# A change to a kernel

A Trainium2 kernel in raw Bass. Each change is traced through the code before it is run; then its result is given, and at the end why.

## The inputs

From the reference program:

~~~python
D_MODEL = 2048
BATCH = 1
SEQ = 256
DEPTH = 2
N_MIXERS = 4
WIDTH = D_MODEL
EPS = 1e-6
CONV_WIDTH = 31
HG_HEAD_DIM = 128
HG_HEADS = WIDTH // HG_HEAD_DIM
HG_CHUNK = 64
DA_HEAD_DIM = 128
DA_HEADS = WIDTH // (2 * DA_HEAD_DIM)
DA_V_DIM = 2 * DA_HEAD_DIM
ROPE_THETA = 500000.0
ROPE_DIM = DA_HEAD_DIM // 4
Q_BLOCK = 128
FN_GROUPS = 8
FN_GROUP_DIM = WIDTH // FN_GROUPS
N_CONV = len(range(0, DEPTH, N_MIXERS))
N_HGRN = len(range(1, DEPTH, N_MIXERS))
N_DIFF = len(range(2, DEPTH, N_MIXERS))
N_FNET = len(range(3, DEPTH, N_MIXERS))
DEPTH_2 = 1
MEM_LEN = 256
NEG = -1e30
BIG = 1e30
NSA_HEADS = 8
NSA_KV_HEADS = 2
NSA_GROUP = NSA_HEADS // NSA_KV_HEADS
NSA_DK = 128
NSA_DV = 128
CMP_LEN = 32
CMP_STRIDE = 16
CMP_HIDDEN = 256
SEL_BLOCK = 64
SEL_TOP = 16
WINDOW = 512
NSA_QBLOCK = 64
GLA_HEADS = 4
GLA_DK = 128
GLA_DV = 256
GLA_GATE_RANK = 16
GLA_GATE_NORM = 16.0
GLA_CHUNK = 64
D_MIX = NSA_HEADS * NSA_DV + GLA_HEADS * GLA_DV
MEM_HEADS = 4
MEM_DH = 128
def setup_inputs(seed=0):
    out = dict(first_inputs(seed))
    for name, value in second_inputs(seed + 1).items():
        if name != "x":
            out[name + "_2"] = value
    return out
def setup_inputs(seed=0):
    import zlib
    import numpy as np
    out = dict(_drawn_inputs(seed))
    spreads = {}
    factors = {'conv_norm': 3.038,
     'conv_ln_g': 3.765,
     'conv_ln_b': 4.4,
     'hgrn_o_norm': 4.997,
     'b_nsa_gate_2': 3.002,
     'g_q_2': 3.324,
     'g_kc_2': 8.0,
     'g_ks_2': 6.338,
     'g_kw_2': 6.245,
     'g_nsa_out_2': 3.0,
     'b_gk_2': 4.192,
     'g_gla_out_2': 3.59,
     'g_cross_2': 8.0,
     'g_mem_2': 8.0,
     'g_cq_2': 8.0,
     'g_ck_2': 8.0,
     'g_ffn_2': 8.0}
    for name, (base, spread) in spreads.items():
        noise = np.random.default_rng([zlib.crc32(name.encode()), seed]).standard_normal(out[name].shape)
        drawn = base * np.exp(spread * noise) if base else spread * noise
        out[name] = jnp.asarray(drawn.astype(out[name].dtype))
    for name, factor in factors.items():
        out[name] = (out[name] * factor).astype(out[name].dtype)
    return out
~~~

## The kernel

This version passes the check below. Parts that the changes do not touch are left out, as marked.

~~~python
from contextlib import ExitStack
import concourse.bass as bass
from concourse import mybir
import numpy as np
import math
F32 = mybir.dt.float32
F32R = mybir.dt.float32r
ACT = mybir.ActivationFunctionType
ALU = mybir.AluOpType
AX_X = mybir.AxisListType.X
P = 128
T = 256
D = 2048
KT = D // P
GRP = 4
CW = KT * P
TAPS = 31
PAD = TAPS // 2
HEADS = 16
CH = 64
NCH = T // CH
# ... lines 22 to 29 left out
C_CONV = 0
C_CONVO = C_CONV + 3 * KT
C_HG = C_CONVO + KT
# ... lines 33 to 55 left out
V_NAMES = [("conv_norm", 16), ("dw", 16 * TAPS), ("dw_b", 16), ("ln_g", 16), ("ln_b", 16),
# ... lines 57 to 103 left out
class At:
    def __init__(self, a, b=0, i=0):
        self.a, self.b, self.i = a, b, i
    def __add__(self, n):
        return At(self.a + n, self.b, self.i)
    def __sub__(self, n):
        return At(self.a - n, self.b, self.i)
    def times(self, n):
        return At(self.a * n, self.b * n, self.i)
    def slot(self, m):
        assert self.b % m == 0 or isinstance(self.i, int)
        return (self.a + (self.b * self.i if isinstance(self.i, int) else 0)) % m
    def turn(self, m):
        if isinstance(self.i, int):
            return At((self.a + self.b * self.i) // m)
        return At(self.a // m, self.b // m, self.i)
    @property
    def v(self):
        if self.b == 0:
            return self.a
        return self.i * self.b + self.a
def wait(eng, sem, at):
    v = at.v if isinstance(at, At) else at
    if isinstance(v, int) and v <= 0:
        return
    eng.wait_ge(sem, v)
class Steps:
# ... lines 131 to 136 left out
    def wait(self, n):
        wait(self.eng, self.sem, At(self.base + n, self.per, self.i))
    def link(self, ins):
        self.wait(self.done(ins))
    def end(self):
        assert not self.per or self.n == self.per, (self.n, self.per)
def build(nc, x_in, mem_in, stream, vectors, constants, out):
    with ExitStack() as ctx:
# ... lines 145 to 178 left out
        CV = at("CV", [P, KT, T])
# ... lines 180 to 182 left out
        CA = at("CA", [P, 2, T])
        DW = at("DW", [P, 2, 4])
        SC = at("SC", [P, 2, T])
        MU = at("MU", [P, T])
        MM = at("MM", [P, T])
        VA = at("VA", [P, T])
        G = ctx.enter_context(nc.psum_tensor("G", [P, NG, 512], F32))
        A = [ctx.enter_context(nc.psum_tensor(f"A{n}", [P, 512], F32)) for n in range(6)]
        raw_ready = [sem(f"raw_ready{s}") for s in range(RING)]
        hi_ready = sem("hi_ready")
        lo_ready = sem("lo_ready")
# ... lines 194 to 210 left out
        def tile(buf, at):
            return buf[:, at.v if isinstance(at, At) else at, :]
        IDENT, ONES, EPSC = con("ident"), con("ones"), con("eps")
# ... lines 214 to 219 left out
        def split_lo(dve, c):
            if isinstance(c.v, int) and c.v >= C_END:
                return
            wait(dve, hi_ready, c + 1)
            nc.vector.tensor_tensor(LO[:, c.slot(RING), :], RAW[:, c.slot(RING), :],
                                    HI[:, c.slot(RING), :].bitcast(F32), ALU.subtract).then_inc(lo_ready, 1)
        def split_lo_pool(pool, c):
            wait(pool, hi_ready, c + 1)
            wait(pool, lo_ready, c)
            nc.gpsimd.tensor_tensor(LO[:, c.slot(RING), :], RAW[:, c.slot(RING), :],
                                    HI[:, c.slot(RING), :].bitcast(F32), ALU.subtract).then_inc(lo_ready, 1)
        def gemm(pe, c, r, kt=KT, operand=None):
            wait(pe, lo_ready, c + 1)
# ... lines 233 to 242 left out
        def gemm_two(pe, c, r, h):
            for g in range(KT // GRP):
                pe.wait_ge(h_ready, h + g + 1)
                for m in range(2):
                    if g == 0:
                        wait(pe, lo_ready, c + m + 1)
# ... lines 249 to 264 left out
        class Norm:
# ... lines 266 to 276 left out
            def root(self, act):
                act.wait_ge(n_ss, self.sq(KT))
                nc.scalar.activation(LR[:], A[self.bank][:, 0:T], ACT.Ln, bias=EPSC, scale=1.0 / D).then_inc(n_ln, 1)
                act.wait_ge(n_ln, self.roots() + 1)
                nc.scalar.activation(RR[:], LR[:], ACT.Exp, scale=-0.5).then_inc(n_rr, 1)
            def scale(self, dve, between=None):
                dve.wait_ge(n_rr, self.roots() + 1)
                wait(dve, mm_done, self.last + 1)
                for g in range(KT // GRP + 1):
                    if g < KT // GRP:
                        if g >= 2:
                            dve.wait_ge(h_ready, self.fill + g - 1)
                        for k in range(GRP):
                            ft = g * GRP + k
                            ins = nc.vector.scalar_tensor_tensor(
# ... lines 292 to 303 left out
        def lo_part(dve, hh, src, g, before=0):
            dve.wait_ge(hh, before + g + 1)
            nc.vector.tensor_tensor(HL[:, g * GRP:(g + 1) * GRP, :], src,
                                    HH[:, g * GRP:(g + 1) * GRP, :].bitcast(F32), ALU.subtract).then_inc(h_ready, 1)
# ... lines 308 to 310 left out
                wait(act, n_ss, n.sq(GRP * (g - 1)))
                nc.scalar.activation(HN[:, g % 2], X[:, g * GRP:(g + 1) * GRP, :], ACT.Square).then_inc(n_sq, GRP)
        def sums_first(pe, n):
            pe.wait_ge(s_x[0], 32)
            for ft in range(KT):
                pe.wait_ge(n_sq, n.sq(GRP * (ft // GRP + 1)))
                nc.tensor.matmul(A[n.bank][:, 0:T], ONES, HN[:, (ft // GRP) % 2, ft % GRP, :], start=(ft == 0),
                                 stop=(ft == KT - 1)).then_inc(n_ss, 1)
        class Project:
            def __init__(self, c0, r0, n, fill, kt=KT, operand=None, ready=0, aside=(None, None, None)):
                self.aside = aside
                self.c0, self.r0, self.n, self.fill, self.kt = c0, r0, n, fill, kt
                self.operand, self.ready = operand, ready
                self.ends = int(c0 + KT == C_END)
            def pe(self, pe):
                if self.operand:
                    pe.wait_ge(ff_lo, self.ready)
                def tiles(i, first):
                    for j in range(4):
                        if first and j < 2 and self.fill is not None:
                            if j == 0:
                                gemm_two(pe, At(self.c0), At(self.r0), self.fill)
                        else:
                            gemm(pe, At(self.c0 + j, 4, i), At(self.r0 + j, 4, i), self.kt, self.operand)
                        if first and j == 1 and self.aside[0]:
                            self.aside[0](pe)
                tiles(0, True)
                with pe.Fori(1, 4) as i:
                    tiles(i, False)
                if self.n:
                    n, mean = self.n, A[self.n.bank][:, 0:T]
                    pe.wait_ge(n_ss, n.sq(KT - 1))
                    nc.tensor.matmul(mean, ONES, LR[:], start=True, stop=False)
                    pe.wait_ge(n_sq, n.sq(KT))
                    nc.tensor.matmul(mean, ONES, SQ[:, (KT - 1) % 2, :], start=False, stop=True).then_inc(n_ss, 1)
            def act(self, act):
                def square(r, ft):
                    taken(act, r)
                    wait(act, n_ss, ft + self.n.sq(-1))
                    nc.scalar.activation(SQ[:, ft.slot(2), :], tile(X, ft), ACT.Square).then_inc(n_sq, 1)
                def tiles(i, first=False):
                    for j in range(4):
                        if first and j == 2 and self.aside[1]:
                            self.aside[1](act)
                        split_hi(act, At(self.c0 + j + 2, 4, i))
                        if self.n and not (first and j == 0):
                            square(At(self.r0 + j - 1, 4, i), At(j - 1, 4, i))
                tiles(0, True)
                with act.Fori(1, 4 - self.ends) as i:
                    tiles(i)
                if self.ends:
                    tiles(3)
                if self.n:
                    square(At(self.r0 + KT - 1), At(KT - 1))
            def dve(self, dve):
                def tiles(i, first=False):
                    for j in range(4):
                        if first and j == 2 and self.aside[2]:
                            self.aside[2](dve)
                        c, r, ft = At(self.c0 + j, 4, i), At(self.r0 + j, 4, i), At(j, 4, i)
                        split_lo(dve, c + 2)
                        wait(dve, mm_done, c + 1)
                        nc.vector.tensor_tensor(tile(X, ft), tile(X, ft), gres(r), ALU.add).then_inc(g_free[r.slot(NG)], 1)
                        if self.n and not (first and j == 0):
                            wait(dve, n_sq, ft + self.n.sq(0))
                            wait(dve, n_ss, ft + self.n.sq(-1))
                            nc.vector.tensor_tensor(LR[:], LR[:], SQ[:, (ft - 1).slot(2), :], ALU.add).then_inc(n_ss, 1)
                apart = int(self.n is not None)
                if apart:
                    nc.vector.memset(LR[:], 0.0).then_inc(n_zero, 1)
                    dve.wait_ge(n_zero, {1: 1, 2: 2, 4: 3}[self.n.n])
                    tiles(0, True)
                with dve.Fori(apart, 4 - self.ends) as i:
                    tiles(i)
                if self.ends:
                    tiles(3)
        cv_tap, cv_done, cv_sq, cv_sums, cv_ln, cv_rr, cv_mu, cv_t, cv_act, cv_hh, cv_pad, cv_tap0, cv_dw = (
            sem(f"cv_{s}") for s in ("tap", "done", "sq", "sums", "ln", "rr", "mu", "t", "act", "hh", "pad", "tap0", "dw"))
        norm_conv = Norm("conv_norm", H_CONV, -1, 5)
        norm_hg = Norm("hgrn_norm", H_HG, C_HG - 1, 5)
# ... lines 391 to 397 stand in the diff
                    for m in range(3):
                        n = 3 * j + m
                        if not (first and n < 2):
                            gemm(pe, At(C_CONV + n, 12, i), At(R_CONV + n, 12, i))
                        elif n == 0:
                            gemm_two(pe, At(C_CONV), At(R_CONV), H_CONV)
                    if not (first and j == 0):
                        conv_sums(pe, At(j - 1, 4, i))
            tiles(0, True)
            with pe.Fori(1, 4) as i:
                tiles(i, False)
            conv_sums(pe, At(KT - 1))
        def conv_sums(pe, ft):
            f = ft.v if isinstance(ft.v, int) else 1
# ... lines 412 to 418 stand in the diff
                wait(act, cv_done, ft + 1)
                wait(act, cv_sums, ft - 1)
                nc.scalar.activation(SC[:, ft.slot(2), :], tile(CV, ft), ACT.Square).then_inc(cv_sq, 1)
            def first_taps(ft, r):
                wait(act, cv_dw, ft + 1)
                taken(act, r + 1)
                wait(act, cv_done, ft - 1)
                for k in range(SUMS):
                    ins = nc.scalar.activation(tap_sum(ft, k), VP[:, ft.slot(2), k:k + T], ACT.Identity,
                                               bias=DW[:, ft.slot(2), SUMS:] if k == 0 else 0.0, scale=DW[:, ft.slot(2), k:k + 1])
                ins.then_inc(cv_tap0, 1)
            def tiles(i, peeled, last=False):
                for j in range(4):
                    ft, c, r = At(j, 4, i), At(C_CONV + 3 * j, 12, i), At(R_CONV + 3 * j, 12, i)
                    split_hi(act, c + 3)
                    wait(act, cv_tap0, ft - 1)
                    wait(act, mm_done, c + 1)
                    if not (peeled and j < 2):
                        taken(act, r - 5)
                    nc.scalar.activation(SG[:, ft.slot(2), :], gres(r), ACT.Sigmoid).then_inc(g_free[r.slot(NG)], 1)
                    first = ft.times(TAPS).v
                    first = slice(V_AT["dw"] + first, V_AT["dw"] + first + SUMS) if isinstance(first, int) else bass.ds(
                        first + V_AT["dw"], SUMS)
                    nc.scalar.activation(DW[:, ft.slot(2), 0:SUMS], VEC[:, first], ACT.Copy)
                    nc.scalar.activation(DW[:, ft.slot(2), SUMS:], vec("dw_b", ft), ACT.Copy).then_inc(cv_dw, 1)
                    split_hi(act, c + 4)
                    first_taps(ft, r)
                    if not (peeled and j == 0):
                        square(ft - 1)
                    if not (last and j == 3):
                        split_hi(act, c + 5)
                    wait(act, mm_done, c + 3)
                    nc.scalar.activation(tile(SZ, ft), gres(r + 2), ACT.Silu).then_inc(g_free[(r + 2).slot(NG)], 1)
            tiles(0, True)
            with act.Fori(1, 3) as i:
                tiles(i, False)
            tiles(3, False, True)
            square(At(KT - 1))
            act.wait_ge(cv_mu, 4)
            nc.scalar.activation(LR[:], VA[:], ACT.Ln, bias=EPSC).then_inc(cv_ln, 1)
            act.wait_ge(cv_ln, 1)
            nc.scalar.activation(RR[:], LR[:], ACT.Exp, scale=-0.5).then_inc(cv_rr, 1)
            for g in range(KT // GRP):
                for k in range(GRP):
                    ft = g * GRP + k
                    act.wait_ge(cv_t, 2 * g + 2)
                    ins = nc.scalar.activation(CV[:, ft, :], CV[:, ft, :], ACT.Silu, bias=vec("ln_b", ft), scale=vec("ln_g", ft))
                ins.then_inc(cv_act, 1)
                act.wait_ge(cv_pad, 3 + g)
                nc.scalar.activation(HH[:, g * GRP:(g + 1) * GRP, :], CV[:, g * GRP:(g + 1) * GRP, :], ACT.Copy).then_inc(cv_hh, 1)
        def conv_dve(dve):
            nc.vector.memset(VP[:, :, 0:PAD], 0.0).then_inc(cv_pad, 1)
            nc.vector.memset(VP[:, :, PAD + T:], 0.0).then_inc(cv_pad, 1)
            dve.wait_ge(cv_pad, 2)
# ... lines 473 to 479 stand in the diff
                    ft, c, r = At(j, 4, i), At(C_CONV + 3 * j, 12, i), At(R_CONV + 3 * j, 12, i)
                    accs = [tap_sum(ft, n) for n in range(SUMS)]
                    def taps(a, b):
                        for k in range(a, b):
# ... lines 484 to 501 stand in the diff
            dve.wait_ge(cv_sums, KT)
            nc.vector.tensor_scalar(MU[:], A[4][:, 0:T], 1.0 / D, None, ALU.mult).then_inc(cv_mu, 1)
# ... lines 504 to 510 stand in the diff
                return v.unsqueeze(1).broadcast_to([P, GRP, T])
            def group(g):
                return CV[:, g * GRP:(g + 1) * GRP, :]
            def centre(g):
                nc.vector.tensor_tensor(group(g), group(g), wide(MU[:]), ALU.subtract).then_inc(cv_t, 1)
            def normalise(g):
                dve.wait_ge(cv_t, 2 * g + 1)
                nc.vector.tensor_tensor(group(g), group(g), wide(RR[:]), ALU.mult).then_inc(cv_t, 1)
            def gated(g):
                dve.wait_ge(cv_act, g + 1)
                nc.vector.tensor_tensor(group(g), group(g), SZ[:, g * GRP:(g + 1) * GRP, :], ALU.mult).then_inc(cv_pad, 1)
            last = KT // GRP - 1
            centre(0)
            dve.wait_ge(cv_rr, 1)
            normalise(0)
            centre(1)
            for g in range(last + 1):
                if g < last:
                    normalise(g + 1)
                gated(g)
                if g + 2 <= last:
                    centre(g + 2)
                lo_part(dve, cv_hh, group(g), g)
        def conv_pool(pool):
# ... lines 535 to 540 stand in the diff
        OMN = at("OMN", [P, 2, HEADS])
        SA = at("SA", [P, 2, T])
        LF = at("LF", [P, 2, T])
        BC = at("BC", [P, 2, T])
        DB = at("DB", [P, 2, T])
        EQ = at("EQ", [P, 2, T])
        EK = at("EK", [P, 2, T])
        E2 = at("E2", [P, 2, NCH, 2])
        QC = at("QC", [P, T])
        QT = at("QT", [P, 2, T])
        KD = at("KD", [P, 2, T])
        VF = at("VF", [P, T])
        VT = at("VT", [P, 2, P])
        KX = at("KX", [P, 2, 2, P])
        SM = at("SM", [P, 2, 2, P])
        ST = at("ST", [P, 2, 3, P])
        SD = at("SD", [P, 2, P])
        SP_ = at("SP_", [P, 2, 3, P])
        SZH = at("SZH", [P, T])
        ZG = at("ZG", [P, T])
        OG = at("OG", [P, T])
        (hg_lb, hg_oml, hg_lf, hg_sc, hg_d, hg_exp, hg_qt, hg_kx, hg_vt, hg_tr, hg_s, hg_sm, hg_kv,
         hg_st, hg_stp, hg_o, hg_sq, hg_ss, hg_ln, hg_rr, hg_og, hg_y, hg_hh) = (
            sem(f"hg_{s}") for s in ("lb", "oml", "lf", "scan", "d", "exp", "qt", "kx", "vt", "tr", "s", "sm", "kv",
                                     "st", "stp", "o", "sq", "ss", "ln", "rr", "og", "y", "hh"))
        norm_mix = Norm("g_mix", H_MIX, C_MIXA - 1, 5)
        hgrn_out = Project(C_HGO, R_HGO, norm_mix, H_HGY)
        STEPS_ST = 15
        def order(d, s):
            return s if d == 0 else NCH - 1 - s
        def kv_product(d, s):
            n = {(0, 0): 0, (0, 2): 1, (1, 1): 2, (0, 1): 0, (1, 0): 1, (1, 2): 2}[d, s]
            return A[2 + order(d, s) % 2][:, n * P:(n + 1) * P]
        def mid(d):
            return CH // 2 - 1 if d == 0 else CH // 2
        def end(d):
            return CH - 1 if d == 0 else 0
        def head_chunk(h, m):
            return h.times(5) + (C_HG + m)
        def head_result(h, m):
            return h.times(5) + (R_HG + m)
        def hgrn_pe(pe):
            def kv(p):
                wait(pe, hg_kx, p + 1)
                wait(pe, hg_vt, p + 1)
                wait(pe, hg_st, p)
                for d in range(2):
                    for s in range(3):
                        c = order(d, s)
                        rows = slice((c % 2) * CH, (c % 2) * CH + CH)
                        mm = nc.tensor.matmul(kv_product(d, s), KX[rows, d, c // 2, :],
                                              VT[rows, c // 2, :], start=True, stop=True)
                mm.then_inc(hg_kv, 1)
            def output(p):
                wait(pe, hg_sm, p + 1)
                wait(pe, hg_st, p + 1)
                wait(pe, hg_og, p)
                for tt in range(2):
                    o = A[5][:, tt * P:(tt + 1) * P]
                    nc.tensor.matmul(o, VT[:, tt, :], SM[:, 0, tt, :], start=True, stop=False)
                    for d, s in [(d, s) for s in range(3) for d in range(2) if order(d, s + 1) // 2 == tt]:
                        c = order(d, s + 1)
                        nc.tensor.matmul(A[5][:, c * CH:(c + 1) * CH], SP_[:, d, s, :],
                                         QT[:, d, c * CH:(c + 1) * CH], start=False, stop=False)
                    mm = nc.tensor.matmul(o, VT[:, tt, :], SM[:, 1, tt, :], start=False, stop=True)
                mm.then_inc(hg_o, 1)
            def sums(p):
                wait(pe, hg_sq, p + 1)
                wait(pe, hg_vt, p + 1)
                nc.tensor.matmul(A[4][:, T:2 * T], ONES, SQ[:, 0, :], start=True, stop=True).then_inc(hg_ss, 1)
            def turn(h):
                taken(pe, head_result(h, 3))
                wait(pe, hg_ln, h)
                for tt in range(2):
                    nc.tensor.transpose(A[4][:, tt * P:(tt + 1) * P], VF[:, tt * P:(tt + 1) * P], IDENT)
                wait(pe, hg_qt, h + 1)
                wait(pe, hg_kx, h)
                for d in range(2):
                    for tt in range(2):
                        n = 2 * d + tt
# ... lines 621 to 653 left out
        def hgrn_act(act):
# ... lines 655 to 674 left out
            def head(h, p):
# ... lines 676 to 700 left out
                for d in range(2):
                    src = BC[:, d, :].rearrange("p (c n) -> p c n", c=NCH)[:, :, (mid(d), end(d))[d]::CH // 2]
                    ins = nc.scalar.activation(E2[:, d, :, :], src, ACT.Exp)
# ... lines 704 to 734 left out
        def hgrn_dve(dve):
# ... lines 736 to 748 left out
            def states(p, st):
# ... lines 750 to 754 left out
                for s in range(3):
# ... lines 756 to 764 left out
                    if s:
                        for d in range(2):
                            c = order(d, s)
                            st.wait(done[d])
                            done[d] = st.done(nc.vector.scalar_tensor_tensor(ST[:, d, s, :], kv_product(d, s),
                                                                             at_end[d][:, c:c + 1], SD[:, d, :], ALU.mult, ALU.add))
# ... lines 771 to 779 left out
            def sums(h):
                for d in range(2):
# ... lines 782 to 785 left out
                    nc.vector.tensor_tensor_scan(rev(BC[:, d, :]), rev(keep), rev(LF[:, d, :]), 0.0, ALU.mult, ALU.add).then_inc(hg_d, 1)
                for d in range(2):
# ... lines 788 to 790 left out
                    nc.vector.tensor_tensor(DB[:, d, :].rearrange("p (c n) -> p c n", c=NCH), b, m, ALU.subtract).then_inc(hg_d, 1)
            def decayed(h):
# ... lines 793 to 798 left out
                for d in range(2):
                    v = h.v
                    one = OML[:, d, v:v + 1] if isinstance(v, int) else OML[:, d, bass.ds(v, 1)]
                    ins = nc.vector.scalar_tensor_tensor(KD[:, d, :], SA[:, d, :], one, EK[:, d, :], ALU.mult, ALU.mult)
# ... lines 803 to 809 left out
            def head(h, p, st):
                c = head_chunk(h, 0)
                split_lo(dve, c + 2)
# ... lines 813 to 816 left out
                split_lo(dve, c + 3)
                if p:
                    states(p, st)
                split_lo(dve, c + 4)
                split_lo(dve, c + 5)
                sums(h)
                split_lo(dve, c + 6)
# ... lines 824 to 826 left out
            for d, n in enumerate(("lbf", "lbb")):
                a0, a1 = V_AT[n + "0"], V_AT[n + "1"]
                nc.vector.tensor_tensor(OMN[:, d, :], VEC[:, a0:a0 + HEADS], VEC[:, a1:a1 + HEADS], ALU.subtract).then_inc(hg_lb, 1)
# ... lines 830 to 906 left out
        def mixa_pe(pe):
            for n, name in enumerate(MIXA):
# ... lines 909 to 915 left out
                else:
                    kv, part = "KV".index(name[0]), int(name[1])
                    wait(pe, lo_ready, c + 1)
# ... lines 919 to 926 left out
                if name in sums_after:
                    g = sums_after.index(name)
                    pe.wait_ge(n_sq, norm_mem.sq(GRP * (g + 1)))
                    for k in range(GRP):
                        nc.tensor.matmul(A[5][:, 0:T], ONES, HN[:, g % 2, k, :], start=(g == 0 and k == 0),
# ... lines 932 to 944 left out
                if name == "V2":
                    pe.wait_ge(mx_ksq, 1)
                    nc.tensor.matmul(A[4][:, 0:2 * N_CMP], ONES, KCR[:, 1, :], start=True, stop=True).then_inc(mx_kss, 1)
                    for n4 in range(4):
                        pe.wait_ge(mx_ksq, 2 + n4)
                        mm = nc.tensor.matmul(A[n4 // 2][:, (n4 % 2) * T:(n4 % 2 + 1) * T], ONES, SQ[:, n4 % 2, :],
# ... lines 951 to 970 left out
        def mixa_act(act):
# ... lines 972 to 976 left out
            for n, name in enumerate(MIXA):
# ... lines 978 to 996 left out
                if name == "K1":
                    act.wait_ge(n_ss, norm_mem.sq(KT))
                    nc.scalar.activation(LR[:], A[5][:, 0:T], ACT.Ln, bias=EPSC, scale=1.0 / D).then_inc(mx_mr, 1)
# ... lines 1000 to 1030 left out
        def mixa_dve(dve):
            nc.vector.memset(VC[:], 0.0).then_inc(mx_zero, 1)
            nc.vector.memset(PTC[:], 0.0).then_inc(mx_zero, 1)
            def windows(kv):
                for head in range(2):
# ... lines 1036 to 1041 left out
                    nc.vector.tensor_tensor(BT[:, head], view, pe_, ALU.add).then_inc(mx_bt, 1)
                    dve.wait_ge(mx_bh, n + 1)
                    dst = slice(head * N_CMP, (head + 1) * N_CMP)
                    nc.vector.tensor_tensor(BLL[:, kv, :, dst], BT[:, head], BLH[:, kv, :, dst].bitcast(F32), ALU.subtract).then_inc(mx_bl, 1)
            for n, name in enumerate(MIXA):
                split_lo(dve, At(C_MIXA + n + 2))
# ... lines 1048 to 1051 left out
                if name in ("V0", "kw0", "V1", "kw1"):
                    g = ("V0", "kw0", "V1", "kw1").index(name)
                    dve.wait_ge(mx_mr, 2)
                    for k in range(g * GRP, (g + 1) * GRP):
                        ins = nc.vector.scalar_tensor_tensor(MB[:, k, :], MB[:, k, :], vec("g_mem", k), RM[:], ALU.mult, ALU.mult)
# ... lines 1057 to 1081 left out
        def mixb_pe(pe):
# ... lines 1083 to 1102 left out
            def sum_q(j):
                wait(pe, ns_sqq, j + 1)
                wait(pe, ns_lo, j - 1)
                nc.tensor.matmul(A[4][:, 0:T], ONES, SQ[:, 0, :], start=True, stop=True).then_inc(ns_ssq, 1)
            def sum_o(p, j):
                wait(pe, ns_sqo, p + 1)
                wait(pe, ns_lq, j)
                nc.tensor.matmul(A[4][:, T:2 * T], ONES, SQ[:, 1, :], start=True, stop=True).then_inc(ns_sso, 1)
# ... lines 1111 to 1145 left out
        def mixb_act(act):
# ... lines 1147 to 1158 left out
            def root(src, ln, lbuf, rr, rbuf, n, bias):
                nc.scalar.activation(lbuf, src, ACT.Ln, bias=EPSC, scale=1.0 / P).then_inc(ln, 1)
# ... lines 1161 to 1208 left out
        def mixb_dve(dve):
# ... lines 1210 to 1217 left out
            def softmax(j, st):
# ... lines 1219 to 1221 left out
                for tt in range(2):
                    n2 = 2 * P * (tt + 1)
                    nc.vector.scalar_tensor_tensor(PB[:, tt, 0:n2], con(f"dist{tt}"), slope, A[tt][:, 0:n2], ALU.mult, ALU.add)
                    k = st.done(nc.vector.scalar_tensor_tensor(PB[:, tt, 512:512 + N_CMP], con("distc", 16 * tt, 16 * tt + N_CMP), slope,
                                                               A[0][:, T + 16 * tt:T + 16 * tt + N_CMP], ALU.mult, ALU.add))
# ... lines 1227 to 1233 left out
            def weigh(j, st):
                wait(dve, ns_e, j + 1)
                st.link(nc.vector.reciprocal(RC[:], SL[:]))
                v = j.v
                gates = GT[:, :, 3 * v:3 * v + 3] if isinstance(v, int) else GT[:, :, bass.ds(v * 3, 3)]
                st.link(nc.vector.tensor_tensor(CF[:], RC[:], gates, ALU.mult))
# ... lines 1240 to 1244 left out
            def head(j, p, st):
                c = mixb_chunk(j, 0)
                split_lo(dve, c + 2)
                split_lo(dve, c + 3)
                if p:
                    turned(p)
                split_lo(dve, c + 4)
# ... lines 1252 to 1254 left out
                split_lo(dve, c + 5)
# ... lines 1256 to 1298 left out
        def gla_pe(pe):
# ... lines 1300 to 1337 left out
            def sums(h):
                wait(pe, gl_sq, h + 1)
                wait(pe, gl_kx, min(h + 2, MEMH))
                for m in range(2):
                    mm = nc.tensor.matmul(A[1][:, T:2 * T], ONES, SQ[:, m, :], start=(m == 0), stop=(m == 1))
# ... lines 1343 to 1363 left out
        def memory_pe(pe):
            wait(pe, mk_sq, 1)
            wait(pe, gl_rr, MEMH)
            for h in range(MEMH):
                mm = nc.tensor.matmul(A[h // 2][:, (h % 2) * T:(h % 2 + 1) * T], ONES, CL[:, h, :], start=True, stop=True)
# ... lines 1369 to 1455 left out
        def gla_dve(dve):
            def gates(h):
                wait(dve, gl_gk, h + 1)
                wait(dve, gl_sc, h)
                nc.vector.tensor_scalar(GA[:], A[0][:, T:2 * T], vec("b_gk", h), None, ALU.add).then_inc(gl_t, 1)
            def decays(h):
                wait(dve, gl_ln, h + 1)
                nc.vector.scalar_tensor_tensor(GA[:], GA[:], 0.0, GL[:], ALU.min, ALU.subtract).then_inc(gl_la, 1)
                wait(dve, gl_la, h + 1)
                wait(dve, gl_exp, h)
                nc.vector.tensor_tensor_scan(GB[:], con("keep", 0, T), GA[:], 0.0, ALU.mult, ALU.add).then_inc(gl_sc, 1)
# ... lines 1467 to 1469 left out
                nc.vector.tensor_tensor(GD[:].rearrange("p (c n) -> p c n", c=NCH), b,
                                        b[:, :, CH // 2 - 1:CH // 2].broadcast_to([P, NCH, CH]), ALU.subtract).then_inc(gl_db, 1)
# ... lines 1472 to 1477 left out
            def turned(h):
# ... lines 1479 to 1482 left out
                for tt in range(2):
                    w = slice(tt * P, (tt + 1) * P)
                    ins = nc.vector.scalar_tensor_tensor(GSM[:, tt, w], A[0][:, w], BIG, con("tri", tt * P, (tt + 1) * P), ALU.min, ALU.mult)
                ins.then_inc(gl_sm, 1)
            def states(h, st):
# ... lines 1488 to 1491 left out
                for s in range(3):
                    if s == 0:
                        st.link(nc.vector.tensor_scalar(GST[:], gla_product(0), e[:, 0, 2:3], None, ALU.mult))
                    else:
                        st.link(nc.vector.tensor_scalar(GSD, GST[:], e[:, s, 1:2], None, ALU.mult))
                        st.link(nc.vector.scalar_tensor_tensor(GST[:], gla_product(s), e[:, s, 2:3], GSD, ALU.mult, ALU.add))
# ... lines 1498 to 1500 left out
                    else:
                        st.link(ins)
            def finish(h):
                wait(dve, gl_rr, h + 1)
                wait(dve, gl_y, 2 * h)
                for m in range(2):
                    ins = nc.vector.scalar_tensor_tensor(GO[:, m, :], A[5][:, m * T:(m + 1) * T], vec("g_gla", m), RR[:], ALU.mult, ALU.mult)
# ... lines 1508 to 1522 left out
            for h in range(MEMH):
                split_lo(dve, At(C_MEM + 2 * h + 2))
                turned(h)
                split_lo(dve, At(C_MEM + 2 * h + 3))
# ... lines 1527 to 1560 left out
        def cross_pe(pe):
# ... lines 1562 to 1580 left out
            def sums_x(g):
                pe.wait_ge(n_sq, norm_ff.sq(GRP * (g + 1)))
                for k in range(GRP):
                    nc.tensor.matmul(A[norm_ff.bank][:, 0:T], ONES, HN[:, g % 2, k, :], start=(g == 0 and k == 0),
                                     stop=(g * GRP + k == KT - 1), skip_group_check=True).then_inc(n_ss, 1)
            def sums(h):
                wait(pe, cr_sq, h + 1)
                nc.tensor.matmul(A[h // 2][:, (h % 2) * T:(h % 2 + 1) * T], ONES, SQ[:, h % 2, :], start=True, stop=True).then_inc(cr_ss, 1)
# ... lines 1589 to 1606 left out
            for cc in range(4):
                c = At(C_CO + cc)
                wait(pe, lo_ready, c + 1)
# ... lines 1610 to 1661 left out
        def cross_dve(dve):
# ... lines 1663 to 1672 left out
            for h in range(3):
                split_lo(dve, At(C_CQ + h + 2))
            scaled(0)
            scaled(1)
            split_lo(dve, At(C_CQ + 5))
# ... lines 1678 to 1691 left out
            for b in range(2):
                ins = nc.vector.tensor_tensor(HL[:, 2 * b:2 * b + 2, :], A[b][:].rearrange("p (a t) -> p a t", a=2),
                                              HH[:, 2 * b:2 * b + 2, :].bitcast(F32), ALU.subtract)
            ins.then_inc(h_ready, 1)
            for cc in range(4):
                split_lo(dve, At(C_CO + cc + 2))
                wait(dve, mm_done, C_CO + cc + 1)
                for b in range(2):
                    x = X[:, 4 * cc + 2 * b:4 * cc + 2 * b + 2, :]
                    nc.vector.tensor_tensor(x, x, A[2 + 2 * (cc % 2) + b][:].rearrange("p (a t) -> p a t", a=2), ALU.add).then_inc(cr_x, 1)
# ... lines 1702 to 1707 left out
        class Part:
# ... lines 1709 to 1744 left out
            def dve(self, dve):
# ... lines 1746 to 1751 left out
                def low(k):
                    g = k + self.f0
                    wait(dve, ff_hi, g + 1)
                    nc.vector.tensor_tensor(tile(FLO, k), FT[:, k.slot(2), :], tile(FHI, k).bitcast(F32), ALU.subtract).then_inc(ff_lo, 1)
                def pair(k, first):
                    c = k.times(2) + self.c
                    split_lo(dve, c + 2)
                    if not first:
                        gated(k - 1)
                    split_lo(dve, c + 3)
# ... lines 1762 to 1840 left out
        def _(dve):
# ... lines 1842 to 1844 left out
            split_lo(dve, At(0))
            norm_conv.scale(dve, lambda: split_lo(dve, At(1)))
# ... lines 1847 to 1865 left out
def _stream(g):
# ... lines 1867 to 1874 left out
    for n, part in enumerate((1, 0, 2)):
        out[C_CONV + n:C_CONVO:3] = w[part * KT:(part + 1) * KT]
    out[C_CONVO:C_HG] = tiles(g["conv_w_out"][0])
# ... lines 1878 to 1885 left out
    gate = np.zeros((D, P), np.float32)
# ... lines 1887 to 1916 left out
def _vectors(g):
# ... lines 1918 to 1923 left out
    for name, src in [("conv_norm", "conv_norm"), ("dw_b", "conv_dw_b"), ("ln_g", "conv_ln_g"),
# ... lines 1925 to 1929 left out
        put(name, cols(g[src][0]))
    put("dw", np.asarray(g["conv_dw"][0]).reshape(TAPS, KT, P).transpose(2, 1, 0).reshape(P, -1))
# ... lines 1932 to 1943 left out
def kernel(**inputs):
# ... lines 1945 to 1955 left out
    return np.ascontiguousarray(got.transpose(1, 0, 2).reshape(D, T).T)[None]
~~~

## The check

Each version is built for the chip and then run in the instruction-level simulator with its race detector on. The run must end, and the outputs must be finite and agree with the reference within bounds. A version can fail by a data race, a semaphore race, a deadlock, NaN or inf, wrong values, a read of memory that it has not written, or a refusal by the build. The simulator fills memory that was never written with NaN and refuses most reads of bytes that still belong to an earlier tile.

## Change 1, to the kernel above

~~~diff
--- before.py
+++ after.py
@@ -391,7 +391,7 @@
         conv_out = Project(C_CONVO, R_CONVO, norm_hg, H_CONVY)
         SUMS = 3
         def tap_sum(ft, n):
-            return CA[:, ft.slot(2), :] if n == 2 else A[ft.slot(2)][:, n * T:(n + 1) * T]
+            return A[2 + ft.slot(2)][:, 0:T] if n == 2 else A[ft.slot(2)][:, n * T:(n + 1) * T]
         def conv_pe(pe):
             def tiles(i, first):
                 for j in range(4):
@@ -412,7 +412,7 @@
             wait(pe, cv_done, ft + 1)
             nc.tensor.matmul(A[4][:, 0:T], ONES, tile(CV, ft), start=(f == 0), stop=(f == KT - 1), skip_group_check=True)
             wait(pe, cv_sq, ft + 1)
-            nc.tensor.matmul(A[3][:, 0:T], ONES, SC[:, ft.slot(2), :], start=(f == 0), stop=(f == KT - 1),
+            nc.tensor.matmul(A[5][:, 0:T], ONES, SC[:, ft.slot(2), :], start=(f == 0), stop=(f == KT - 1),
                              skip_group_check=True).then_inc(cv_sums, 1)
         def conv_act(act):
             def square(ft):
@@ -473,7 +473,8 @@
             def tap(ft, k, acc):
                 src = VP[:, ft.slot(2), k:k + T]
                 w = vec("dw", ft.times(TAPS) + k)
-                return nc.vector.scalar_tensor_tensor(acc, src, w, acc, ALU.mult, ALU.add)
+                out = CA[:, ft.slot(2), :] if k == TAPS - 2 else acc
+                return nc.vector.scalar_tensor_tensor(out, src, w, acc, ALU.mult, ALU.add)
             def tiles(i):
                 st = Steps(dve, cv_tap, 4 * (TAPS - 2), i)
                 for j in range(4):
@@ -484,18 +485,17 @@
                             if k >= 2 * SUMS:
                                 st.wait(st.n - SUMS + 1)
                             st.done(tap(ft, k, accs[k % SUMS]))
-                    wait(dve, lo_ready, c + 3)
-                    split_lo(dve, c + 3)
                     taken(dve, r)
                     wait(dve, mm_done, c + 2)
                     nc.vector.tensor_tensor(VP[:, ft.slot(2), PAD:PAD + T], gres(r + 1), SG[:, ft.slot(2), :],
                                             ALU.mult).then_inc(g_free[(r + 1).slot(NG)], 1)
-                    split_lo(dve, c + 4)
+                    wait(dve, lo_ready, c + 3)
+                    split_lo(dve, c + 3)
                     wait(dve, cv_tap0, ft + 1)
                     taps(SUMS, TAPS)
                     st.wait(st.n)
-                    st.link(nc.vector.tensor_tensor(accs[2], accs[1], accs[2], ALU.add))
-                    nc.vector.tensor_tensor(tile(CV, ft), accs[0], accs[2], ALU.add).then_inc(cv_done, 1)
+                    st.link(nc.vector.tensor_tensor(CA[:, ft.slot(2), :], accs[1], CA[:, ft.slot(2), :], ALU.add))
+                    nc.vector.tensor_tensor(tile(CV, ft), accs[0], CA[:, ft.slot(2), :], ALU.add).then_inc(cv_done, 1)
                 st.end()
             with dve.Fori(0, 4) as i:
                 tiles(i)
@@ -504,7 +504,7 @@
             dve.wait_ge(cv_mu, 1)
             nc.vector.tensor_tensor(MM[:], MU[:], MU[:], ALU.mult).then_inc(cv_mu, 1)
             dve.wait_ge(cv_mu, 2)
-            nc.vector.scalar_tensor_tensor(VA[:], A[3][:, 0:T], 1.0 / D, MM[:], ALU.mult, ALU.subtract).then_inc(cv_mu, 1)
+            nc.vector.scalar_tensor_tensor(VA[:], A[5][:, 0:T], 1.0 / D, MM[:], ALU.mult, ALU.subtract).then_inc(cv_mu, 1)
             dve.wait_ge(cv_mu, 3)
             nc.vector.tensor_scalar(VA[:], VA[:], 0.0, None, ALU.max).then_inc(cv_mu, 1)
             def wide(v):
@@ -535,6 +535,7 @@
             with pool.Fori(0, 4) as i:
                 for j in range(4):
                     split_lo_pool(pool, At(C_CONV + 3 * j + 2, 12, i))
+                    split_lo_pool(pool, At(C_CONV + 3 * j + 4, 12, i))
         at = Layout(AFTER_HN)
         Y = at("Y", [P, KT, T])
         OML = at("OML", [P, 2, HEADS])
~~~

### Trace

1. The diff, in order.
 - `tap_sum(ft, 2)` moves from SBUF `CA` to PSUM `A[2]` / `A[3]`, columns 0:T.
 - The sum-of-squares matmul moves from `A[3]` to `A[5]`.
 - `tap` for k = TAPS - 2 = 29 writes to `CA` instead of its accumulator.
 - In the DVE loop the gating product comes before `wait(lo_ready, c + 3)` and `split_lo(c + 3)`. `split_lo(c + 4)` is removed from DVE. The two final adds use `CA`.
 - `VA` reads `A[5]`.
 - `conv_pool` gains `split_lo_pool(C_CONV + 3*j + 4)`, which increments `lo_ready` from the Pool queue.

2. Accumulators. For k = 3..30, accumulator 2 takes k = 5, 8, ..., 29, so k = 29 is its last tap. It reads `A[2 + slot]` and writes `CA`. Accumulator 1 ends at k = 28 and accumulator 0 at k = 30. Is `CA` complete at the adds? `st.wait(st.n)` stands before the first add, and `st.link` covers the second. The step count is 28 taps plus one link = 29 = TAPS - 2, so `st.end()` holds.

3. Operand legality. A tap reads `VP` in SBUF and one PSUM accumulator. The adds read `accs[1]` with `CA`, then `accs[0]` with `CA`: one PSUM tensor each. The Trainium skill (PSUM page) allows at most one PSUM tensor input to a VectorE instruction, and fp32 output to PSUM is legal. With three accumulators in PSUM, the old `accs[1] + accs[2]` would have broken that; the diversion at k = 29 avoids it.

4. Reuse of the new banks. ACT writes `A[2 + slot]` in `first_taps(ft)` after `wait(act, cv_done, ft - 1)`, so DVE has finished ft - 2 on that slot. While DVE works ft = 4 in `A[0]`, `A[2]`, ACT may write ft = 5 in `A[1]`, `A[3]`: different banks. DVE starts after `cv_tap0 >= ft + 1`. The DVE write of `CA` for ft comes after that same wait, which implies `cv_done >= ft - 1`, so the final add of ft - 2 has completed. The PE no longer touches `A[3]` in this phase. No collision here.

5. `A[5]`. `norm_conv` also uses bank 5. Could the first squares matmul clear it before `root` has read it? The matmul follows `cv_done >= 1`, which follows DVE's norm scaling, which waits on `n_rr`, which follows the Ln reading `A[5]`. It is ordered. At the other end `VA` is read before `cv_ln`, `cv_rr`, the normalising and `lo_part`. The PE enters `conv_out` only after `h_ready` from `lo_part`, before any norm_hg matmul into bank 5. That closes.

6. `VP` with the product moved forward. The product for ft overwrites the slot of ft - 2. DVE's own taps were waited on through `st.wait(st.n)`. ACT's first taps of ft - 2 are covered by `cv_tap0`, on which DVE waited in that trip. The removed and moved splits did not carry these orders.

7. Does the new order deadlock? Take ft = 1, c = 3 (with `C_CONV` = 0). The product waits `mm_done >= 5`, needing gemm of chunk 4, needing `lo_ready >= 5`. Chunk 4 is split by Pool after `lo_ready >= 4`, which DVE's chunk 3 supplied in trip 0 before its taps. Pool then takes chunk 5 with `lo_ready >= 5`, DVE takes chunk 6 after `lo_ready >= 6`, and Pool takes 7 after `lo_ready >= 7`. Every need points backwards. ACT's `split_hi(c + 4)` still precedes `first_taps`. No cycle is visible; the body of `split_hi` is left out.

8. `lo_ready` ownership. Chunks 0 and 1 come from DVE before the loop. Inside it Pool makes 3ft + 2 and 3ft + 4, and DVE makes 3ft + 3.
 - ft = 0: Pool 2 (waits 2), DVE 3 (waits 3), Pool 4 (waits 4).
 - ft = 7: Pool 23, DVE 24 (waits 24), Pool 25 (waits 25).
 - ft = 15, c = 45: Pool 47 (waits 47), DVE 48 (waits 48), Pool 49 (waits `hi_ready >= 50` and `lo_ready >= 49`).
 Each hand-over in the loop has a wait.

9. The exit. `C_CONVO = C_CONV + 3 * KT` = 48. The last split by Pool is therefore chunk 49, the second chunk of `conv_out`. Formerly DVE made 48 and 49 itself and continued with 50. Now DVE's next split is `split_lo(dve, c + 2)` in `Project.dve`, chunk 50. `split_lo` waits only `hi_ready >= c + 1` = 51; it has no wait on `lo_ready`.

10. Does something else order Pool's increment 50 (chunk 49) before DVE's for chunk 50? After its loop DVE waits on `cv_sums`, `cv_mu`, `cv_rr`, `cv_t`, `cv_act`, `cv_hh` and `n_zero`.
 - `cv_sums >= 16` comes from the PE, whose last gemm before it is chunk 47, needing `lo_ready >= 48` only.
 - The ACT signals come from work that never waits on chunk 49's low part.
 - `hi_ready >= 51` comes from ACT's `split_hi(50)`. Its body is left out, but the needs of a ring slot reach back to chunk 50 - RING. In the loop chunks c..c+2 are live together, so RING exceeds 1 and chunk 49 is not among them.
 - The PE does wait for `lo_ready >= 50` in `gemm_two` for chunk 49, but `split_lo(50)` waits for nothing after that gemm; DVE's `mm_done` wait comes after its split.
 No printed edge closes the question. The lines calling the phases are left out, so a wait there cannot be excluded, though the earlier version needed none.

11. Consequence. After DVE's chunk 48, `lo_ready` is 49. Pool's chunk 49 and DVE's chunk 50 can each make it 50. `gemm_two` waits `wait(pe, lo_ready, c + m + 1)` with m = 1, value 50, meant for chunk 49. If DVE came first, the PE would read `LO` of chunk 49 unwritten. The centring and normalising tail normally gives Pool ample time, so values would probably be right, but elapsed time is not a semaphore order. A wait that two unordered increments can meet is a semaphore race.

12. Weighing. The bank moves, the tap diversion, operand rules and loop hand-overs close. The one fault is at the loop exit: Pool now owns chunk 49, while DVE's chunk 50 has only a `hi_ready` wait. A data race on `LO` would be the derived effect; the unordered increments of `lo_ready` are met first. The forecast is a semaphore race at the change from `conv_dve` to `conv_out`.

Verdict before the run: it fails with a semaphore race (chance of passing: 14 in 100).

### Result

The version failed with a semaphore race.

~~~text
SemaphoreRace: DVE (I-14597) increments semaphore 105:lo_ready from 50 to 51 and is not ordered after PE (I-1583)'s wait for it >= 50, which can be met by Pool (I-17112) (incremented it to 50) and also by this update: on hardware the wait may pass after either.
~~~

## Trying a fix

Steps 10 and 11 found this: Pool's increment of `lo_ready` to 50 is chunk 49, DVE's to 51 is chunk 50, and PE's wait for 50 is in `gemm_two`. A repair can order DVE's split after Pool's; a wait ending `conv_dve` does so.

~~~diff
--- before.py
+++ after.py
@@ -532,4 +532,5 @@
                     centre(g + 2)
                 lo_part(dve, cv_hh, group(g), g)
+            wait(dve, lo_ready, C_CONVO + 2)
         def conv_pool(pool):
             with pool.Fori(0, 4) as i:
~~~

The wait asks for 50, which only Pool's chunk 49 can supply, so DVE's next increment follows every increment that PE's wait counts. Pool needs `hi_ready` 50, made before the last `first_taps`, and `lo_ready` 49, made by DVE in its loop, so no cycle appears. At the entry, Pool already waits for 2. The remaining risk is a fault later in the program that this race hid; the traced bank and tap moves make that a small one. Chance of passing: 90 in 100.

The patched version passed the check.

The run confirms that DVE's next split, ordered after Pool's chunk 49, ends the race and brings no deadlock; the patched version was not run on a chip. It is a cure: one wait supplies the missing order and gives up only DVE's freedom to split chunk 50 before Pool has finished 49. All of the change stays. The forecast's claim about `hi_ready` 50 rests on the left-out body of `split_hi`. No other printed place needs mending.

## Why change 1 failed

For a wait for at least a count, an increment it did not count is safe when ordered after the wait, or after the increments that it counted. DVE's split of chunk 50 was ordered after neither.

Before the change DVE split 48, 49 and 50 on its own queue, and Pool's last chunk was 47, which DVE's `wait(dve, lo_ready, c + 3)` covered.

On a chip the engines run unsynchronised except for semaphores (the Trainium skill, architecture page), so a late Pool could let PE read the old contents of chunk 49's `LO` slot. The long normalising tail probably makes that rare.

The trace in hindsight. The forecast was right. Steps 8 to 10 decided it: the ownership table, the exit at `C_CONVO` = 48, and a `split_lo` for chunk 50 that waits only for `hi_ready`. The failing run settles the doubt in step 10 about left-out lines: neither the phase calls nor the body of `split_hi` orders DVE after Pool. Step 7's freedom from a cycle rested partly on `split_hi`'s left-out body, and the patched version, with the same loop, bears it out. In the patched run the check also found no second fault behind the first.

To carry over. When splits that share one counting semaphore move to another engine, check the last trip against the next phase: the following chunk's increment must be ordered after the other engine's final increment, or after the wait that counts it. A wait by the engine that takes the following chunk, as inside the loop, is one way; an order through other semaphores serves as well.
